# A change to a kernel

A Trainium2 kernel in Tile. Each change is traced through the code before it is run; then its result is given, and at the end why.

## The inputs

From the reference program:

~~~python
D_MODEL = 1024
BATCH = 1
SEQ = 256
DEPTH = 2
N_MIXERS = 2
N_HEADS = 16
HEAD_DIM = 64
ATTN_WIDTH = N_HEADS * HEAD_DIM
FOX_BLOCK = 128
FOX_IN = 4 * ATTN_WIDTH + N_HEADS
NSA_GROUPS = 4
NSA_REP = N_HEADS // NSA_GROUPS
KV_WIDTH = NSA_GROUPS * HEAD_DIM
CMP_LEN = 32
CMP_STRIDE = 16
CMP_HIDDEN = 256
SEL_LEN = 64
N_SELECT = 8
SEL_QCHUNK = 32
WINDOW = 512
WIN_BLOCK = 128
N_BRANCH = 3
NSA_IN = 2 * ATTN_WIDTH + 6 * KV_WIDTH + N_BRANCH * N_HEADS
ROPE_THETA = 500000.0
ROPE_DIM = HEAD_DIM // 4
NORM_EPS = 1e-6
NEG = -1e30
FORCE = 1e6
N_FOX = (DEPTH + 1) // 2
N_NSA = DEPTH // 2
DEPTH_2 = 1
N_HEADS_2 = D_MODEL // HEAD_DIM
N_SB_HEADS = N_HEADS_2 // 2
N_DIL_HEADS = N_HEADS_2 - N_SB_HEADS
SB_WIDTH = N_SB_HEADS * HEAD_DIM
DIL_WIDTH = N_DIL_HEADS * HEAD_DIM
MIX_WIDTH = SB_WIDTH + DIL_WIDTH
IN_WIDTH = 3 * SB_WIDTH + 3 * DIL_WIDTH
DILATED_PATTERNS = ((128, 1), (512, 4), (2048, 16))
Q_BLOCK = 128
D_FF = ((8 * D_MODEL + 3 * 256 - 1) // (3 * 256)) * 256
def setup_inputs(seed=0):
    out = dict(first_inputs(seed))
    for name, value in second_inputs(seed + 1).items():
        if name != "x":
            out[name + "_2"] = value
    for name, value in third_inputs(seed + 2).items():
        if name != "x":
            out[name + "_3"] = value
    return out
def setup_inputs(seed=0):
    import zlib
    import numpy as np
    out = dict(_drawn_inputs(seed))
    spreads = {}
    factors = {'nsa_pe_k': 8.0,
     'ln1_g_2': 2.707,
     'ln1_b_2': 2.738,
     'b_ada_3': 8.0,
     'norm_mix_g_3': 8.0,
     'pool_scale_3': 8.0,
     'norm_ffn_g_3': 34.53,
     'norm_final_g_3': 9.214}
    for name, (base, spread) in spreads.items():
        noise = np.random.default_rng([zlib.crc32(name.encode()), seed]).standard_normal(out[name].shape)
        drawn = base * np.exp(spread * noise) if base else spread * noise
        out[name] = __import__('jax').numpy.asarray(drawn.astype(out[name].dtype))
    for name, factor in factors.items():
        out[name] = (out[name] * factor).astype(out[name].dtype)
    return out
~~~

## The kernel

This version passes the check below. Parts that the changes do not touch are left out, as marked.

~~~python
import math
from contextlib import ExitStack
import numpy as np
import concourse.bass as bass
import concourse.tile as tile
from concourse import mybir
F32 = mybir.dt.float32
F32R = mybir.dt.float32r
BF = mybir.dt.bfloat16
I32 = mybir.dt.int32
U32 = mybir.dt.uint32
AF = mybir.ActivationFunctionType
OP = mybir.AluOpType
PSUM = bass.MemoryType.PSUM
P = 128
D = 1024
S = 256
NH = 16
HD = 64
BIG = 1e30
MIXED = {"fox_qk": [("fox_qk", 0), ("fox_qk", 1), ("fox_z", 0), ("fox_qk", 2), ("fox_qk", 3), ("fox_z", 1), ("fox_qk", 4),
                    ("fox_qk", 5), ("fox_z", 2), ("fox_qk", 6), ("fox_qk", 7), ("fox_z", 3)],
         "nsa_q": [("nsa_q", 0), ("nsa_ck1", 0), ("nsa_ck1", 1), ("nsa_cv1", 0), ("nsa_cv1", 1), ("nsa_z", 0),
                   ("nsa_q", 1), ("nsa_z", 1), ("nsa_q", 2), ("nsa_z", 2), ("nsa_q", 3), ("nsa_z", 3)]}
R_FOX, R_NSA, R_M2, R_M3 = 0.4, 4, 0.55, 0.4
R_TAIL = 0.7
R_PEER, TOK, OHCOST, EVCOST = 0.43, 4, 2.1, 1.0
SB = (3, 3, 3, 3, 2)
NORM_ON = ("vector", "gpsimd", "gpsimd", None, "vector")
# ... lines 30 to 36 stand in the diff
        w.reshape(k // P, P, m // P, P).transpose(2, 1, 0, 3).reshape(m // P, P, k))
def n_chunks(w):
    k, m = w.shape
    n = m // 512
    return np.ascontiguousarray(
        w.reshape(4, 2, P, n, 512).transpose(3, 0, 2, 1, 4).reshape(n * 4, P, D))
def pad_cols(w, m):
    return np.concatenate([w, np.zeros((w.shape[0], m - w.shape[1]), w.dtype)], axis=1)
def vec(v):
    return np.ascontiguousarray(v.reshape(-1, P).T)
def constants():
    c = {}
    c["ident"] = np.eye(P, dtype=np.float32)
    i = np.arange(P)
    tri = np.where(i[None, :] > i[:, None], np.float32(BIG), np.float32(0))
    c["causal"] = np.concatenate([tri, np.zeros((P, P), np.float32), tri], axis=1)
    c["sel"] = -np.tile(np.eye(32, NH, dtype=np.float32), (4, 1)) * (np.arange(P) < 96)[:, None].astype(np.float32)
    half = HD // 8
    inv = np.power(np.float32(500000.0), -np.arange(half, dtype=np.float32) * np.float32(2.0 / (2 * half))).astype(np.float32)
    def rope(pos):
        ang = (pos.astype(np.float32)[:, None] * inv[None, :]).astype(np.float32)
        co, si = np.cos(ang).astype(np.float32).T, np.sin(ang).astype(np.float32).T
        n = len(pos)
        ct, st_ = np.ones((HD, n), np.float32), np.zeros((HD, n), np.float32)
        ct[:half], ct[half:2 * half] = co, co
        st_[:half], st_[half:2 * half] = -si, si
        return np.concatenate([ct, ct]), np.concatenate([st_, st_])
    c["ropeC"], c["ropeS"] = rope(np.arange(S))
    c["cmpC"], c["cmpS"] = rope(np.arange(16) * 16 + 31)
    end = np.arange(16) * 16 + 31
    ok = (end[None, :] <= np.arange(S)[:, None]) & (np.arange(16) < 15)[None, :]
    ok = ok.reshape(2, P, 16).transpose(1, 0, 2)
    c["cmask"] = np.where(ok, 0, BIG).astype(np.float32).reshape(P, 32)
    c["cok"] = ok.astype(np.float32).reshape(P, 32)
    c["sbmask"] = np.where(i[:, None] >= i[None, :], np.float32(-BIG), np.float32(0))
    c["ntri"] = np.where(i[:, None] >= i[None, :], np.float32(-1), np.float32(0))
    c["head64"] = np.kron(np.eye(2, dtype=np.float32), np.full((HD, HD), 1.0 / HD, np.float32))
    dist = np.arange(S)[:, None] - np.arange(S)[None, :]
    mult = ((dist <= 128).astype(np.float64) + ((dist % 4 == 0) & (dist <= 512)) + ((dist % 16 == 0) & (dist <= 2048)))
    mult = np.where(dist >= 0, mult, 0)
    slopes = np.exp2(-8.0 * (np.arange(8) + 1.0) / 8)
    with np.errstate(divide="ignore"):
        dil = np.where(mult > 0, slopes[:, None, None] * dist - np.log(mult), BIG).astype(np.float32)
    c["dil"] = np.concatenate([dil[:, :P, :P], dil[:, P:, :]], axis=2).transpose(1, 0, 2)
    cnt = np.stack([np.minimum(np.arange(S) + 1, wd) for wd in (2, 4, 8, 16)]).astype(np.float32)
    c["invcnt"] = np.broadcast_to((np.float32(1) / cnt).reshape(1, 4, S), (P, 4, S))
    c["evenrow"] = ((np.arange(P) // 16) % 2 == 0).astype(np.float32)[:, None]
    c["oddrow"] = ((np.arange(P) // 16) % 2 == 1).astype(np.float32)[:, None]
    return c
CONSTS = {"sel": NH, "causal": 384, "ropeC": 256, "ropeS": 256, "cmpC": 16, "cmpS": 16,
          "cmask": 32, "cok": 32, "evenrow": 1, "oddrow": 1, "sbmask": 128, "ntri": 128, "head64": 128}
ALPHA = 2.0 ** 0.25
VECS = ["g0", "g1", "gf", "gm", "ln1g", "ln1b", "ln2g", "ln2b", "nm3", "nf3", "psc"]
def layout(inp):
    a = {k: np.asarray(v) for k, v in inp.items()}
    o = {}
    o["xT"] = np.ascontiguousarray(a["x"][0].T.reshape(8, P, S).transpose(1, 0, 2))
    w = a["fox_w_in"][0]
    o["fox_f"] = t_chunks(pad_cols(w[:, 3072:3088], P))
    qk = np.stack([w[:, :1024].reshape(D, 8, P), w[:, 1024:2048].reshape(D, 8, P)], axis=2)
    o["fox_qk"] = t_chunks(qk.reshape(D, 2048))
    o["fox_v"] = n_chunks(w[:, 2048:3072])
    o["fox_z"] = t_chunks(w[:, 3088:4112])
    o["fox_o"] = t_chunks(a["fox_w_out"][0])
    w = a["nsa_w_in"][0]
    heads = [h for gp in range(2) for r in range(4) for h in (8 * gp + r, 8 * gp + 4 + r)]
    hc = np.concatenate([np.arange(h * HD, h * HD + HD) for h in heads])
    kv = [w[:, 1024 + 256 * i:1280 + 256 * i] for i in range(6)]
    o["nsa_c"] = t_chunks(np.concatenate([kv[0], kv[1]], axis=1))
    o["nsa_k"] = t_chunks(np.concatenate([kv[2], kv[4]], axis=1))
    o["nsa_v"] = n_chunks(np.concatenate([kv[3], kv[5]], axis=1))
    o["nsa_g"] = t_chunks(pad_cols(w[:, 2560:2608], P))
    o["nsa_q"] = t_chunks(w[:, :1024][:, hc])
    o["nsa_z"] = t_chunks(w[:, 2608:3632][:, hc])
    o["nsa_o"] = t_chunks(a["nsa_w_out"][0][hc])
    for n in "kv":
        w1 = a[f"nsa_w_c{n}1"][0]
        o[f"nsa_c{n}1"] = np.ascontiguousarray(
            w1.reshape(4, 4, P, 256).transpose(0, 2, 1, 3).reshape(4, P, D))
        pe = a[f"nsa_pe_{n}"][0].T
# ... lines 117 to 125 left out
    o["b2_qk"] = t_chunks(np.concatenate(ab, axis=1))
    o["b2_v"] = n_chunks(np.concatenate([w[:, 1024:1536], w[:, 2560:3072]], axis=1))
    o["b2_o"] = t_chunks(a["w_out_2"][0])
# ... lines 129 to 131 left out
    o["b2_ffn"] = np.ascontiguousarray(np.concatenate([gu, dn], axis=1).reshape(66, P, D))
# ... lines 133 to 168 left out
class Weights:
# ... lines 170 to 184 left out
    def split(self, n):
        nc = self.nc
        while self.np < n and self.ns < len(self.order):
# ... lines 188 to 197 left out
            nc.scalar.copy(hi, r)
# ... lines 199 to 218 left out
def program(tc, A, out, upto=99):
    nc = tc.nc
    ctx = ExitStack()
    with ctx:
# ... lines 223 to 243 left out
        for n in ("fox_f", "fox_v", "fox_qk", "fox_o", "nsa_c", "nsa_k", "nsa_g", "nsa_v", "nsa_q", "nsa_o", "b2_v", "b2_qk", "b2_o", "b2_ffn", "b3_v", "b3_qk", "b3_u",
                  "b3_g", "b3_br", "b3_o", "pq", "pu", "pv"):
            idx = range(A[n].shape[0])
            if n == "b2_ffn":
# ... lines 248 to 251 left out
            if n in ADA:
                w = [t for i, t in enumerate(w) for t in ([t, (A["ada"][next(mods)], ada)] if i in ADA[n] else [t])]
# ... lines 254 to 288 left out
        def split(dst, kt, t):
            nc.scalar.copy(dst[0][:, kt, :], t)
# ... lines 291 to 356 left out
                nc.scalar.activation(l, p, AF.Ln, bias=eps5, scale=1.0 / D)
                r = ph.tile([P, S], F32, name="rstd")
                nc.scalar.activation(r, l, AF.Exp, scale=-0.5)
                return r
        def cols(r):
            c = cst.tile([P, 2], F32, name="rcol")
            for tb in range(2):
                p = ps.tile([P, P], F32, name="o")
                nc.tensor.transpose(p, r[:, tb * P:(tb + 1) * P], ident)
                nc.vector.tensor_copy(c[:, tb:tb + 1], p[:, 0:1])
            return c
        def mm3(o, w, x, start, stop):
            (wh, wl), (xh, xl) = w, x
            nc.tensor.matmul(o, wh, xh, start=start, stop=False)
            nc.tensor.matmul(o, wh, xl, start=False, stop=False)
            nc.tensor.matmul(o, wl, xh, start=False, stop=stop)
        def proj(n, x, evac, K=8, step=2, banks=("pj",), solo=0, late=0):
            todo = list(range(late)) + list(range(late, n - solo, 2)) + list(range(n - solo, n)) + [n]
            held = []
            for i, c0 in enumerate(todo[:-1]):
                m = todo[i + 1] - c0
                p = ps.tile([P, 2, S], F32, name=banks[i % len(banks)])
                def mm(kt, j, wh, wl, p=p):
                    s = slice(kt * P, kt * P + P)
                    mm3(p[:, j, :], (wh[:, s], wl[:, s]), (x[0][:, kt, :], x[1][:, kt, :]), kt == 0, kt == K - 1)
                for j in range(m):
                    w = W.next()
                    for kt in range(K - (c0 < late)):
                        mm(kt, j, *w)
                        if kt % step == step - 1:
                            yield
                if c0 < late:
                    held.append((c0, p, m, mm, w))
                    if c0 < late - 1:
                        continue
                    for h in held:
                        h[3](K - 1, 0, *h[4])
                        evac(*h[:3])
                else:
                    evac(c0, p, m)
                yield
        def proj_nat(n, x, evac, banks=("pj",)):
            for c in range(n):
                pp = [ps.tile([P, 512], F32, name=banks[c % len(banks)]) for _ in range(2)]
                for t in range(4):
                    wh, wl = W.next()
                    for k in range(2):
                        kt = 2 * t + k
                        s = slice(k * 512, k * 512 + 512)
                        for tb in range(2):
                            q = slice(tb * P, tb * P + P)
                            st, sp = kt == 0, kt == 7
                            nc.tensor.matmul(pp[tb], x[0][:, kt, q], wh[:, s], start=st, stop=False)
                            nc.tensor.matmul(pp[tb], x[0][:, kt, q], wl[:, s], start=False, stop=False)
                            nc.tensor.matmul(pp[tb], x[1][:, kt, q], wh[:, s], start=False, stop=sp)
                        yield
                for tb in range(2):
                    evac(c, tb, pp[tb])
                yield
        def sigmoid_(e, z):
            nc.scalar.activation(e, z, AF.Exp, scale=-1.0)
            nc.scalar.activation(e, e, AF.Ln, bias=1.0)
            nc.scalar.activation(e, e, AF.Exp, scale=-1.0)
        cnt = {"qk": 0}
        stacks = {}
        low = {"of": None}
        HALF = (slice(0, 64), slice(64, 128))
        def lows(n, *shape):
            r = [ph.tile([P, 2, *shape], F32R, name=f"low{i}") for i in range(n)]
            for t in r:
                nc.gpsimd.memset(t.bitcast(F32), 0.0)
            return r
        def stack(rows, cols):
            if low["of"] != i_blk:
                low.update(of=i_blk, n=lows(SB[i_blk], S))
            r = ph.tile([P, 2, S], F32R, name="str", bufs=SB[i_blk])
            c = ph.tile([P, 2, S], F32R, name="stc", bufs=SB[i_blk])
            cl = low["n"].pop(0)
            low["n"].append(cl)
            for e in range(2):
# ... lines 437 to 445 stand in the diff
            r = r[:, rows * P:rows * P + P]
            nc.tensor.matmul(o, r, cols(c), start=start, stop=False, skip_group_check=skip)
            nc.tensor.matmul(o, r, cols(cl), start=False, stop=stop, skip_group_check=skip)
        def attn_scores(bias_mm, bias, st2, e):
            s = ps.tile([P, 512], F32, name="s")
            for qb in range(2):
                mm_stack(s[:, qb * S:qb * S + S], st2, e, qb, lambda x: x, bias_mm is None or qb == 0, bias_mm is None, bias_mm is not None)
            if bias_mm is not None:
                nc.tensor.matmul(s, bias_mm[0], bias_mm[1][:, None, :].to_broadcast([P, 2, S]), start=False, stop=True,
                                 skip_group_check=True)
            return softmax((s[:, 0:P], s[:, S:2 * S]), bias)
        def softmax(s, bias):
            sm = wk.tile([P, 384], F32, name="sm")
            st = wk.tile([P, 6], F32, name="st")
            for qb, (o, n) in enumerate(((0, 128), (128, 256))):
                nc.vector.tensor_tensor_reduce(
                    out=sm[:, o:o + n], in0=s[qb], in1=bias[:, o:o + n], op0=OP.add, op1=OP.min,
                    scale=1.0, scalar=3e38, accum_out=st[:, qb:qb + 1])
            pe = wk.tile([P, 384], F32, name="pe")
            for qb, (o, n) in enumerate(((0, 128), (128, 256))):
                nc.scalar.activation(pe[:, o:o + n], sm[:, o:o + n], AF.Exp, bias=st[:, qb:qb + 1],
                                     scale=-1.0, accum_out=st[:, 2 + qb:3 + qb])
            nc.vector.reciprocal(st[:, 4:6], st[:, 2:4])
            return pe, st
        def attn_norm(pe, st, gate=None):
            pn = wk.tile([P, 384], F32, name="pn")
            for qb, (o, n) in enumerate(((0, 128), (128, 256))):
                getattr(nc, NORM_ON[i_blk]).tensor_scalar(pn[:, o:o + n], pe[:, o:o + n], st[:, 4 + qb:5 + qb],
                                                1.0 if gate is None else gate[qb], op0=OP.mult, op1=OP.mult)
            return pn
        def attn_transpose(pn, copy=nc.vector.tensor_copy):
            p = ps.tile([P, 384], F32, name="t")
            nc.tensor.transpose(p[:, 0:128], pn[:, 0:128], ident)
            nc.tensor.transpose(p[:, 128:256], pn[:, 128:256], ident)
            nc.tensor.transpose(p[:, 256:384], pn[:, 256:384], ident)
            pt = wk.tile([P, 384], F32, name="ptw")
            copy(pt, p)
            return pt
        CP = (nc.vector.tensor_copy, nc.scalar.copy)
        def attn_av(o, pt, v, start=True, stop=True):
            nc.tensor.matmul(o, v(0), pt[:, 0:256], start=start, stop=False)
            nc.tensor.matmul(o[:, 128:256], v(1), pt[:, 256:384], start=False, stop=stop)
        def values(dst, c, p, r):
            hi, lo = (t[:, c[0], c[1]] for t in dst)
            nc.scalar.mul(hi, p, r)
            nc.vector.scalar_tensor_tensor(lo, p, r, hi.bitcast(F32), op0=OP.mult, op1=OP.subtract)
        def probs(pt, h, src):
            if h % 2 == 0:
                pt[h // 2] = [ph.tile([P, 2, 384], F32R, name=n, bufs=2) for n in ("pth", "ptl")]
            hi, lo = (t[:, h % 2, :] for t in pt[h // 2])
            nc.scalar.copy(hi, src)
            nc.vector.tensor_tensor(lo, src, hi.bitcast(F32), op=OP.subtract)
        def transposed(pn):
            p = ps.tile([P, 384], F32, name="t")
            for i in range(3):
                nc.tensor.transpose(p[:, i * P:i * P + P], pn[:, i * P:i * P + P], ident)
            return p
        def pair_av(pt, v, c):
            o = ps.tile([P, 2, S], F32, name="o")
            hi, lo = pt
            for kb in range(2):
                q = slice(0, S) if kb == 0 else slice(S, S + P)
                vh, vl = (t[:, kb, c] for t in v)
                for i, (w, x) in enumerate(((vh, hi), (vl, hi), (vh, lo))):
                    nc.tensor.matmul(o[:, :, kb * P:], w, x[:, :, q], start=kb == 0 and i == 0, stop=kb == 1 and i == 2)
            return o
        def resid(nxt):
            def f(c0, p, m):
                for j in range(m):
                    nc.vector.tensor_tensor(xT[:, c0 + j, :], p[:, j, :], xT[:, c0 + j, :], op=OP.add)
                    nxt.add(c0 + j)
            return f
        def gated(og, c, po, sz):
            t = wk.tile([P, S], F32, name="sp")
            nc.vector.tensor_tensor(t, po, sz[:, c, :], op=OP.mult)
            split(og, c, t)
        def gated_pair(og, c, o, sz):
            t = wk.tile([P, S], F32, name="sp")
            for e, a in enumerate(HALF):
                nc.vector.tensor_tensor(t[a], o[a, e, :], sz[a, c, :], op=OP.mult)
# ... lines 526 to 551 left out
        def fox(st1):
# ... lines 553 to 557 left out
            def stats():
# ... lines 559 to 570 left out
                rc = cols(rstd)
# ... lines 572 to 644 left out
        def nsa(st1):
# ... lines 646 to 653 left out
            rc = cols(rstd)
# ... lines 655 to 692 left out
            def blocks():
                his = ph.tile([P, 2, 1040], F32R, name="zh", tag="bufA")
                los = ph.tile([P, 2, 1040], F32R, name="zl", tag="bufB")
                for ab in range(2):
# ... lines 697 to 703 left out
                    nc.scalar.copy(hi, t)
# ... lines 705 to 755 left out
            def key_stacks():
                k2 = ph.tile([P, 2, 2, 2, S], F32R, name="k2")
                kl = [ph.tile([P, 2, 2, S], F32R, name="kl", tag=t) for t in ("Z", "kl")]
                for e in range(2):
                    a, b = HALF[e], HALF[1 - e]
                    nc.scalar.copy(k2[a, e], KK[a])
                    nc.scalar.copy(k2[b, e], KK[a])
# ... lines 763 to 765 left out
            def q_evac(c0, p, m):
# ... lines 767 to 772 left out
                for c in range(c0, c0 + 2):
                    for e in range(2):
                        a, b = HALF[e], HALF[1 - e]
                        nc.scalar.copy(q2[a, c - c0, e, :], q[a, c - c0, :])
# ... lines 777 to 907 left out
        def mixer2(st1):
# ... lines 909 to 922 left out
            rc = cols(rstd)
# ... lines 924 to 937 left out
            def finish(c, po):
                o = ph.tile([P, S], F32, name="fo", bufs=2)
                for e, a in enumerate(HALF):
                    nc.scalar.copy(o[a], po[a, e, :])
# ... lines 942 to 999 left out
        def ffn2(st1):
# ... lines 1001 to 1019 left out
            def evac(f):
                def e(c0, p, m):
# ... lines 1022 to 1028 left out
                    nc.scalar.copy(ah, t)
# ... lines 1030 to 1058 left out
        def mixer3(st1):
# ... lines 1060 to 1070 left out
            def v_evac(c, tb, p):
                nc.scalar.copy(vN[:, tb, :], p)
            qk = {}
            def qk_evac(c0, p, m):
                c = c0 // 2
                x = ph.tile([P, 2, S], F32, name="rx", bufs=2)
                nc.scalar.copy(x, p)
# ... lines 1078 to 1082 left out
            def u_evac(c0, p, m):
                nc.scalar.copy(u[:, c0:c0 + 2, :], p)
            pp = (ph.tile([P, 4, S], F32R, name="pph"), ph.tile([P, 4, S], F32R, name="ppl"))
            def pooled():
# ... lines 1087 to 1098 left out
                for g in range(0, 4, 2):
# ... lines 1100 to 1102 left out
                    for j in range(2):
                        t = wk.tile([P, S], F32, name="sp")
                        nc.scalar.mul(t, p[:, j, :], V["psc"][:, g + j:g + j + 1])
                        nc.scalar.copy(pp[0][:, g + j, :], t)
                        nc.vector.tensor_tensor(pp[1][:, g + j, :], t, pp[0][:, g + j, :].bitcast(F32), op=OP.subtract)
            oa = (ph.tile([P, 4, S], F32R, name="oah"), ph.tile([P, 4, S], F32R, name="oal"))
            def attn():
                st, po = {}, {}
                for i in range(11):
# ... lines 1112 to 1122 left out
                    if 2 <= i <= 9:
# ... lines 1124 to 1128 left out
                        if h % 2 == 1:
                            nc.scalar.copy(oa[0][:, c, :], po[c])
# ... lines 1131 to 1164 left out
        def peer(hx, ph, hp):
# ... lines 1166 to 1205 left out
            def q_evac(h):
                def f(c0, p, m):
                    q = qs[h % 2]
                    nc.scalar.copy(q, p)
                return f
            def scores(h):
# ... lines 1212 to 1218 left out
                nc.scalar.copy(s, sp)
# ... lines 1220 to 1228 left out
            def routing():
# ... lines 1230 to 1282 left out
                for n, src in (("i1T", lambda b: ij[:, b, 0, :]), ("i2T", lambda b: ij[:, b, 1, :]), ("gT", lambda b: g[:, b, :])):
# ... lines 1284 to 1287 left out
                    for i in range(3 if n == "gT" else 1):
                        d = ph.tile([P, S], BF, name=f"{n}{i}")
                        nc.scalar.copy(d, r)
# ... lines 1291 to 1312 left out
            def combine():
# ... lines 1314 to 1338 left out
                for t0 in range(0, S, 4):
# ... lines 1340 to 1349 left out
                    for i in range(2):
# ... lines 1351 to 1355 left out
                        if m < hi:
                            av = a[i][:, m - lo:64, t0:t0 + 4].rearrange("p n t -> p t n")
                            nc.scalar.copy(av, p[:, :, m:hi])
# ... lines 1359 to 1366 left out
            def load(n):
                src = a[n // 64][:, n % 64, :]
                ah, al = wp[:, n % 3, 0, :], wp[:, n % 3, 1, :]
                nc.scalar.copy(ah, src)
# ... lines 1371 to 1393 left out
        def token_major():
            xN = hxp.tile([P, 2, D], F32, name="hxh")
            for tb in range(2):
                for h in range(2):
# ... lines 1398 to 1400 left out
                    nc.scalar.copy(xN[:, tb, h * 512:h * 512 + 512], p)
            gf = [xT[:, 4 * i:4 * i + 4, :].rearrange("p a b -> p (a b)") for i in range(2)]
            for h in range(2):
# ... lines 1404 to 1407 left out
                nc.scalar.copy(gf[0][:, h * 512:h * 512 + 512], p)
# ... lines 1409 to 1490 left out
~~~

## The check

Each version is built for the chip and then run in the instruction-level simulator with its race detector on. The run must end, and the outputs must be finite and agree with the reference within bounds. A version can fail by a data race, a semaphore race, a deadlock, NaN or inf, wrong values, a read of memory that it has not written, or a refusal by the build. The simulator fills memory that was never written with NaN and refuses most reads of bytes that still belong to an earlier tile. Tile gives a tile its slot at its first write; tiles of one tag take their slots in the order in which the code first writes them, while other ready work may be reordered; a deadlock over slots is found when the kernel is built. The race detector takes semaphore waits and drains, with what follows from them, as order. Queue order serves between TensorE's matmuls and transposes, except in the row-tile case below; on another engine it does not order a compute instruction's write after an earlier compute instruction's read, whatever the distance. It also counts as data races, when nothing orders them, two engines on one PSUM bank and 32-partition quadrant, reads included; two matmuls from different row tiles of one tiling mode into one bank and quadrant; and two Pool instructions in which different Q7 cores both read or both write the same 16 partitions, the cores being counted from each operand's start partition. A wait on an engine's compute instruction covers its earlier compute instructions. Most reads of SBUF or PSUM bytes last written under another tensor's name are refused, padding included.

## Change 1, to the kernel above

~~~diff
--- before.py
+++ after.py
@@ -30,7 +30,7 @@
 LATE_O, LATE_M2, LATE_M3 = 2, 3, 2
 LAST = 2
 WARM, B_RMS, B_LAYER = 12, 3, 2
-ADA = {"b2_v": range(2, 8), "b2_qk": range(16), "b2_ffn": {*range(7, 64, 3), *range(8, 50, 6)}}
+ADA = {"b2_qk": range(8, 16, 2), "b2_o": range(8), "b2_ffn": [i for i in range(60) if i % 5 in (1, 3, 4)]}
 def t_chunks(w):
     k, m = w.shape
     return np.ascontiguousarray(
@@ -437,9 +437,9 @@
                 a, b = HALF[e], HALF[1 - e]
                 nc.scalar.copy(r[a, e, :], rows[a])
                 nc.scalar.copy(c[a, e, :], cols[a])
+                nc.scalar.dma_start(c[b, e, :], c[a, e, :])
                 nc.vector.tensor_tensor(r[b, e, :], rows[a], r[a, e, :].bitcast(F32), op=OP.subtract)
                 nc.vector.tensor_tensor(cl[a, e, :], cols[a], c[a, e, :].bitcast(F32), op=OP.subtract)
-                nc.scalar.copy(c[b, e, :], cols[a])
             return r, c, cl
         def mm_stack(o, st, e, rows, cols, start, stop, skip=False):
             r, c, cl = (t[:, e, :] for t in st)
~~~

### Trace

1. Hunk 1 replaces `ADA`. The ada chunks leave `b2_v`, thin out in `b2_qk`, enter `b2_o`, and are respaced in `b2_ffn`. It touches the weight stream order and `next(mods)`. Hunk 2, in `stack`, removes `nc.scalar.copy(c[b, e, :], cols[a])` and adds `nc.scalar.dma_start(c[b, e, :], c[a, e, :])` two lines earlier. It touches tile `c` (tag `stc`, `[P, 2, S]`, F32R) and the Activation queue.

2. Does the count of ada chunks still match? Before: `range(2, 8)` gives 6 and `range(16)` gives 16. `range(7, 64, 3)` gives 19 (7 to 61) and `range(8, 50, 6)` gives 7 (8 to 44). The first of those two is 1 mod 3 and the second 2 mod 3, so they are disjoint: 26. The sum is 48. After: `range(8, 16, 2)` gives 4, `range(8)` gives 8, and 60 indices with 3 residues of 5 give 36. The sum is 48, so `next(mods)` is called equally often.

3. Do the indices exist? `b2_qk` holds at least 16 chunks by the old `range(16)`, so 8, 10, 12 and 14 exist. `b2_o` comes from `t_chunks(a["w_out_2"][0])`, with 1024 output columns giving 8 chunks. `b2_ffn` is reshaped to 66, and its last ada index is 59 where it was 61. All ada chunks still precede block 3's weights. Counting therefore closes.

4. Do the ada chunks inside `b2_o` harm `proj` with held chunks? With `LATE_M2` at 3, if the `b2_o` call passes it as `late`, the chunks 0, 1 and 2 are held as `(c0, p, m, mm, w)` until `h[3](K - 1, 0, *h[4])`. Ada chunks then fall between them in the stream: 0, ada, 1, ada, 2. If each ada chunk took a slot of the same split ring and held it as long, the ring would need five live entries instead of three. The ring depth, the handling of ada entries in `Weights`, and the `b2_o` call are among the left-out lines. This place stays open and is not evidence of a failure.

5. Hunk 2, trip e = 0: a is partitions 0 to 63, b is 64 to 127. `nc.scalar.copy(c[a, e, :], cols[a])` writes c[0:64, 0, 0:256]. The new DMA then reads those bytes and writes c[64:128, 0, 0:256]. Trip e = 1 swaps the halves: it reads c[64:128, 1, :] and writes c[0:64, 1, :]. Source and destination do not overlap. Both halves of each e are written before `mm_stack` reads `cols(c)`.

6. Is the DMA ordered after the copy that produces its source? Both go through the Activation queue, but a queue alone is no completion order. Tile tracks the read after the write on tile `c` and generates the semaphore. The matmul's read after the DMA is tracked the same way. The `tensor_tensor` into `cl` only reads c[a, e], alongside another reader.

7. Are the values unchanged? The old line rounded cols[a] to F32R on its way into partitions b. The new one would move the already rounded bits from partitions a, which hold the same columns. As a pure byte copy this gives equal numbers.

8. Is the operand legal for that queue? The destination is `c`, allocated as `ph.tile([P, 2, S], F32R, name="stc", ...)`, and no `.bitcast(F32)` appears on either side. The Trainium skill's page "DMA: Bandwidth & Descriptors" states that a float32r source is read as float32, so a float32r destination always counts as a cast, and that a cast during DMA belongs to SWDGE, issued from GpSimd. It adds that this split is enforced at build time. A DMA issued from `nc.scalar` is HWDGE. Equal dtypes on the two sides therefore do not help: this instruction is a casting DMA on a queue that may not cast.

9. Is the line reached? `stack` is defined for the attention blocks, and its inner loop adds the DMA for both e without a condition. `attn_scores` and `mm_stack` consume its `st2`, and `SB = (3, 3, 3, 3, 2)` sizes its rings per block. The callers themselves are left out, but the rings are set for these blocks, so the first traced call meets the refusal.

10. Weighing: the chunk counts, indices, ordering and values close. The held `b2_o` weights remain unknown, and a slot cycle there would be found only once scheduling runs. The F32R destination on an HWDGE queue is certain on every schedule and met earlier, as the instruction is created. The forecast is a refusal by the build at `nc.scalar.dma_start(c[b, e, :], c[a, e, :])`.

Verdict before the run: the build refuses it (chance of passing: 6 in 100).

### Result

The version was refused by the build.

~~~text
ValueError: only gpsimd can initiate dmas that cast (dtypes that differ, or float32r to float32r), but attempted to cast in_=AP(tensor=Tile(name='stc_488', shape=VecI64([128, 2, 256]), dtype=dt.float32r, base_partition=0, manual_sbuf_range=None, manual_base_name=None, donated_from=None), offset=0, ap=[[512, 64], [1, 256]], const_val=None, runtime_checks=(), dep_tracking_offset=None) to out=AP(tensor=Tile(name='stc_488', shape=VecI64([128, 2, 256]), dtype=dt.float32r, base_partition=0, manual_sbuf_range=None, manual_base_name=None, donated_from=None), offset=32768, ap=[[512, 64], [1, 256]], const_val=None, runtime_checks=(), dep_tracking_offset=None)
  line 217, in drain: for _ in g:
  line 396, in proj: evac(c0, p, m)
  line 608, in qk_evac: stacks[c0 // 2] = stack(qk[:, 0, :], qk[:, 1, :])
  line 440, in stack: nc.scalar.dma_start(c[b, e, :], c[a, e, :])
~~~

## Trying a fix

Step 8 found it: the refused `in_` and `out` are both `stc_488`, `float32r`, at offsets 0 and 32768 = 64 * 512, hence trip e = 0, issued from `nc.scalar`. Viewing both sides as F32 removes the cast and keeps the copy on that queue.

~~~diff
--- before.py
+++ after.py
@@ -438,5 +438,5 @@
                 nc.scalar.copy(r[a, e, :], rows[a])
                 nc.scalar.copy(c[a, e, :], cols[a])
-                nc.scalar.dma_start(c[b, e, :], c[a, e, :])
+                nc.scalar.dma_start(c[b, e, :].bitcast(F32), c[a, e, :].bitcast(F32))
                 nc.vector.tensor_tensor(r[b, e, :], rows[a], r[a, e, :].bitcast(F32), op=OP.subtract)
                 nc.vector.tensor_tensor(cl[a, e, :], cols[a], c[a, e, :].bitcast(F32), op=OP.subtract)
~~~

With F32 on both sides the DMA moves the already rounded bytes, so the refusal should go and the values stay. The F32 memset in `lows` shows that a memset through an F32 view may write an F32R tile that feeds matmuls. The main risk is what the refusal hid: the ada chunks now falling between held weights of `b2_o` could close a cycle over slots, since the ring depth is left out. Chance of passing: 74 in 100.

The patched version passed the check.

The pass confirms that an F32 view on both sides removes the refused cast, with outputs within bounds; it was not run on a chip. The patch cures the fault for the check and gives up nothing: the DMA stays on the Activation queue and no order is added. The cycle over slots that the forecast feared rested on left-out lines and did not appear. Neither hunk was tested alone.

## Why change 1 failed

The rule that decides the case stands in the message and in the Trainium skill's page "DMA: Bandwidth & Descriptors": only gpsimd may issue a DMA that casts, and float32r to float32r counts as a cast, because the source is read as float32. Before the change, `nc.scalar.copy(c[b, e, :], cols[a])` was a compute instruction, to which no rule for DMAs applied.

On a chip. The build refuses this version, so no program exists and nothing reaches a chip.

The trace in hindsight. The forecast was right, and step 8 decided it. Step 9 rested on the callers being left out; the traceback shows `qk_evac` reaching `stack`. Step 4 rested on left-out lines about the held `b2_o` weights. The refusal came before that could matter, but the patched version keeps the same `ADA` line and passes, so the check finds no fault there. Step 7's reading of the DMA as a pure byte copy fits the pass of the patched version. The counts in step 2 recompute: 6 + 16 + 26 = 48 and 4 + 8 + 36 = 48.

To carry over. When a copy is turned into a DMA, check the issuing engine and the dtype of both operands: a DMA casts when its dtypes differ, and float32r to float32r counts as a cast even though the two dtypes are equal. Only gpsimd may issue a DMA that casts. Where the bytes are already rounded, an F32 view on both sides makes it a plain copy.
